# A change to a kernel

A Trainium2 kernel in Tile. Each change is traced through the code before it is run; then its result is given, and at the end why.

## The inputs

From the reference program:

~~~python
D_MODEL = 2048
BATCH = 1
SEQ = 256
DEPTH = 1
DEC_BATCH = 8
DEC_SEQ = 4
PAST_LEN = 2048
PAGE_SIZE = 128
D_CONV = D_MODEL // 2
CONV_A_WIDTH = 3
N_HEADS = 8
HEAD_DIM = 128
D_GDN = N_HEADS * HEAD_DIM
GDN_CONV_WIDTH = 4
CHUNK = 64
D_FF = 4 * D_MODEL
ALPHA = (2 * DEPTH) ** 0.25
BETA_INIT = (8 * DEPTH) ** -0.25
LN_EPS = 1e-5
NORM_EPS = 1e-6
SPLITS = (D_CONV, D_CONV, D_CONV, D_GDN, D_GDN, D_GDN, D_GDN, N_HEADS, N_HEADS, D_MODEL, D_MODEL)
D_PROJ = sum(SPLITS)
kernel_name = 'hybrid_shortconv_gdn_deepnorm_step'
_drawn_inputs = setup_inputs
def setup_inputs(seed: int = 0) -> dict:
    key = jax.random.key(seed)
    ks = jax.random.split(key, 24)
    f32 = jnp.float32
    nrm = lambda k, shape, s: jax.random.normal(k, shape, f32) * s
    col_scale = jnp.concatenate([
        jnp.ones((2 * D_CONV,), f32), jnp.full((D_CONV,), BETA_INIT, f32),
        jnp.ones((2 * D_GDN,), f32), jnp.full((D_GDN,), BETA_INIT, f32),
        jnp.ones((D_GDN + 2 * N_HEADS + 2 * D_MODEL,), f32)])
    dt = jnp.exp(jax.random.uniform(ks[5], (DEPTH, N_HEADS), f32, np.log(1e-3), np.log(1e-1)))
    return {
        'x_prompt': nrm(ks[0], (BATCH, SEQ, D_MODEL), 1.0),
        'x_sample': nrm(ks[1], (DEC_BATCH, DEC_SEQ, D_MODEL), 1.0),
        'state_conv_a': nrm(ks[2], (DEPTH, DEC_BATCH, CONV_A_WIDTH - 1, D_CONV), 1.0),
        'state_gdn_conv': nrm(ks[3], (DEPTH, DEC_BATCH, GDN_CONV_WIDTH - 1, 3 * D_GDN), 1.0),
        'state_gdn': nrm(ks[4], (DEPTH, DEC_BATCH, N_HEADS, HEAD_DIM, HEAD_DIM), 0.1),
        'w_in': nrm(ks[6], (DEPTH, D_MODEL, D_PROJ), D_MODEL ** -0.5) * col_scale,
        'conv_a_w': nrm(ks[7], (DEPTH, CONV_A_WIDTH, D_CONV), CONV_A_WIDTH ** -0.5),
        'gdn_conv_w': nrm(ks[8], (DEPTH, GDN_CONV_WIDTH, 3 * D_GDN), GDN_CONV_WIDTH ** -0.5),
        'a_log': jnp.log(jax.random.uniform(ks[9], (DEPTH, N_HEADS), f32, 1.0, 16.0)),
        'dt_bias': dt + jnp.log(-jnp.expm1(-dt)),
        'gdn_norm_w': 1.0 + nrm(ks[10], (DEPTH, HEAD_DIM), 0.02),
        'w_a_out': nrm(ks[11], (DEPTH, D_CONV, D_MODEL), BETA_INIT * D_CONV ** -0.5),
        'w_b_out': nrm(ks[12], (DEPTH, D_GDN, D_MODEL), BETA_INIT * D_GDN ** -0.5),
        'w_o': nrm(ks[13], (DEPTH, D_MODEL, D_MODEL), BETA_INIT * D_MODEL ** -0.5),
        'ln1_g': 1.0 + nrm(ks[14], (DEPTH, D_MODEL), 0.02),
        'ln1_b': nrm(ks[15], (DEPTH, D_MODEL), 0.02),
        'w_up': nrm(ks[16], (DEPTH, D_MODEL, D_FF), BETA_INIT * D_MODEL ** -0.5),
        'w_down': nrm(ks[17], (DEPTH, D_FF, D_MODEL), BETA_INIT * D_FF ** -0.5),
        'ln2_g': 1.0 + nrm(ks[18], (DEPTH, D_MODEL), 0.02),
        'ln2_b': nrm(ks[19], (DEPTH, D_MODEL), 0.02),
    }
def setup_inputs(seed=0):
    import zlib
    import numpy as np
    out = dict(_drawn_inputs(seed))
    spreads = {}
    factors = {'gdn_norm_w': 32.5, 'ln1_g': 7.372, 'ln1_b': 7.294, 'ln2_g': 8.091, 'ln2_b': 8.28}
    for name, (base, spread) in spreads.items():
        noise = np.random.default_rng([zlib.crc32(name.encode()), seed]).standard_normal(out[name].shape)
        drawn = base * np.exp(spread * noise) if base else spread * noise
        out[name] = __import__('jax').numpy.asarray(drawn.astype(out[name].dtype))
    for name, factor in factors.items():
        out[name] = (out[name] * factor).astype(out[name].dtype)
    return out
~~~

## The kernel

This version passes the check below. Parts that the changes do not touch are left out, as marked.

~~~python
from contextlib import ExitStack
import numpy as np
import concourse.bass as bass
import concourse.tile as tile
from concourse import mybir
from concourse._compat import with_exitstack
F32 = mybir.dt.float32
F32R = mybir.dt.float32r
I32 = mybir.dt.int32
AF = mybir.ActivationFunctionType
ALU = mybir.AluOpType
PSUM = bass.MemoryType.PSUM
P = 128
# ... lines 14 to 19 left out
H = 8
# ... lines 21 to 52 left out
    same = k // 4 == m // 4
# ... lines 54 to 89 left out
def hybrid_kernel(ctx: ExitStack, tc: tile.TileContext, A):
# ... lines 91 to 101 left out
    def nm(s):
        counter[0] += 1
        return f"{s}{counter[0]}"
    def gtile():
        n = nm("g")
        return gp.tile([P, 512], F32, tag="g", name=n)
    def bc(ap, n):
        sh = list(ap.shape)
        return ap.unsqueeze(len(sh)).to_broadcast(sh + [n])
    def bmid(ap, n):
        sh = list(ap.shape)
        return ap.unsqueeze(1).to_broadcast([sh[0], n] + sh[1:])
    act, dve, pe, gps, sp = nc.scalar, nc.vector, nc.tensor, nc.gpsimd, nc.sync
    def tt(out, a, b, op):
        dve.tensor_tensor(out=out, in0=a, in1=b, op=op)
    def stt(out, a, s, b, o0, o1):
        dve.scalar_tensor_tensor(out=out, in0=a, scalar=s, in1=b, op0=o0, op1=o1)
    MUL, ADD, SUB, MIN, MAX = ALU.mult, ALU.add, ALU.subtract, ALU.min, ALU.max
# ... lines 120 to 131 left out
    def load(i):
        if i >= len(blocks):
            return
        gi, r0, k0, _, _ = blocks[i]
        t = wp.tile([P, KB, GW], F32, tag="raw", name=nm("raw"))
# ... lines 137 to 140 left out
    def split_hi(i, step=KB):
        if i < len(blocks):
            his[i] = wp.tile([P, KB, GW], F32R, tag="hi", name=nm("hi"))
            for k in range(0, KB, step):
                act.copy(his[i][:, k:k + step], raw[i][:, k:k + step])
    def split_lo(i, step=KB):
        if i < len(blocks):
            los[i] = wp.tile([P, KB, GW], F32R, tag="lo", name=nm("lo"))
# ... lines 149 to 151 left out
    def matmuls(i):
        gi, r0, k0, first, last = blocks[i]
        if first:
            gi["ps"] = acp.tile([P, 2, 512], F32, tag="acc", name=nm("acc"))
# ... lines 156 to 161 left out
        for k in range(kb):
            for t in range(gi["cols"] // P):
# ... lines 164 to 167 left out
                st = first and k == 0
# ... lines 169 to 181 left out
    ao0 = ap_.tile([P, 2, H, NT], F32, tag="ao", name="ao0").rearrange("p a h t -> p (a h t)")
# ... lines 183 to 189 left out
    def msk(n):
        a, b = CI_AT[n]
        return ci[:, a:b]
# ... lines 193 to 205 left out
    gd = {}
    acts_x = lambda: (xh, xl)
    hooks = {}
    def conv_evac(sec, G, p):
        def piece(t):
            hh = 2 * p + t
            ti = sec * 8 + 4 * G + hh
            tl = {}
            def f(ps):
                gpool = gd["pool"]
                w1 = gpool.tile([P, 640], F32, tag="w1", name=nm("w1"), bufs=2)
# ... lines 217 to 219 left out
                gps.memset(pad[:, 0:3], 0.0)
                gps.tensor_copy(sm[:, :, 0:3], hw[:, ti, 0:24].rearrange("p (b j) -> p b j", j=3))
# ... lines 222 to 227 left out
                gps.tensor_copy(stB[:, ti, :].rearrange("p (g j) -> p g j", j=3),
                                pad[:, 256:319].rearrange("p (g s) -> p g s", s=7)[:, :, 0:3])
            def f2(ps):
                cv = tl["cv"]
                cs = cv[:, 259:315].rearrange("p (b s) -> p b s", s=7)[:, :, 0:4]
                if sec == 2:
                    act.activation(gd["v", G][:, hh // 2, :, hh % 2, :],
                                   cv[:, 0:NP_].rearrange("p (c x) -> p c x", c=4), AF.Silu)
                    act.activation(gd["vs", G][:, hh], cs, AF.Silu)
                else:
                    side_ = hh % 2 if sec == 1 else 1 - hh % 2
                    act.activation(gd["kq", G][:, hh, :, side_, :],
                                   cv[:, 0:NP_].rearrange("p (c x) -> p c x", c=4), AF.Silu)
                    act.activation(gd["kqs", G][:, 1 - sec, hh], cs, AF.Silu)
# ... lines 242 to 248 left out
    for G in range(2):
        mark["kqv", G] = len(blocks)
        for sec, c0 in ((1, C_K), (0, C_Q), (2, C_V)):
            for p in range(2):
                add_group(w_in, c0 + 512 * G + GW * p, 0, KT, acts_x, conv_evac(sec, G, p))
        mark["kqv_end", G] = len(blocks)
    def h_evac(p):
        def f(ps):
            hs = gd["pool"].tile([P, 2, NT], F32, tag="hs", name=nm("hs"))
            act.copy(hs, ps[:, :, 0:NT])
            gd["hs"] = hs
        return [f]
    def gc_evac(p):
        def f(ps):
            pool_ = gd["pool"]
            pc, cc = (pool_.tile([P, 640], F32, tag="w1", name=nm("w1"), bufs=2).rearrange("p (t c) -> p t c", t=2)
                      for _ in range(2))
            gd["pc"], gd["cc"] = pc, cc
            hs = gd["hs"]
            gps.memset(pc[:, :, 0:2], 0.0)
            tt(pc[:, :, 2:258], ps[:, :, 0:NP_], hs[:, :, 0:NP_], MUL)
            for t in range(2):
                sm = pc[:, t, 258:306].rearrange("p (b s) -> p b s", s=6)
                gps.tensor_copy(sm[:, :, 0:2], hwa[:, 2 * p + t, 0:16].rearrange("p (b j) -> p b j", j=2))
                tt(sm[:, :, 2:6], ps[:, t, NP_:NT].rearrange("p (b s) -> p b s", s=4),
                   hs[:, t, NP_:NT].rearrange("p (b s) -> p b s", s=4), MUL)
        def f2(ps):
            pc, cc = gd["pc"], gd["cc"]
            for t in range(2):
# ... lines 278 to 282 left out
                gps.tensor_copy(stA[:, ti, :].rearrange("p (g j) -> p g j", j=2),
                                pc[:, t, 256:310].rearrange("p (g s) -> p g s", s=6)[:, :, 0:2])
        return [f, f2]
    def gb_evac(p):
        def f(ps):
            cc = gd["cc"]
            tt(gd["ao"][:, 0, 2 * p:2 * p + 2, 0:NP_], ps[:, :, 0:NP_], cc[:, :, 0:NP_], MUL)
            for t in range(2):
                tt(gd["ao"][:, 0, 2 * p + t, NP_:NT].rearrange("p (b s) -> p b s", s=4),
# ... lines 292 to 299 left out
    def z_evac(p):
        def f(ps):
            sz = gd["pool"].tile([P, 2, NT], F32, tag="hs", name=nm("sz"))
            act.activation(sz, ps[:, :, 0:NT], AF.Silu)
            o = gd["ao"][:, 1, 2 * p:2 * p + 2, :]
# ... lines 305 to 310 left out
    def sig_evac(ps):
        sg = ph["pool"].tile([P, 2, NT], F32, tag="sg", name=nm("sg"), bufs=2)
# ... lines 313 to 318 left out
    def yb_evac(p):
        def f(ps):
# ... lines 321 to 324 left out
            t = ph["pool"].tile([P, 2, NT], F32, tag="yt", name=nm("yt"), bufs=2)
# ... lines 326 to 336 left out
    def wo_evac(p):
        q = slice(2 * p, 2 * p + 2)
        def resid(ps):
            pl = ph["pool"]
            if p == 0:
                ph["dl"] = pl.tile([P, KT, NX], F32R, tag="R3", name="dl")
                ph["dh"] = pl.tile([P, KT, NX], F32R, tag="R4", name="dh")
                t = ap_.tile([P, 2, H, NT], F32, tag="ao", name="lns").rearrange("p a h t -> p (a h) t")
# ... lines 345 to 350 left out
            ph["s"] = pl.tile([P, 2, NT], F32, tag="yt", name=nm("s"), bufs=2)
# ... lines 352 to 354 left out
            if p:
                tt(dd, dd, bmid(ph["c"], 2), SUB)
        def shift(ps):
            cps = gtile()
# ... lines 359 to 361 left out
            tt(dd, dd, bmid(ph["c"], 2), SUB)
        def scaled(ps):
            dd, qa, da = ph["s"], ph["qa"], ph["da"]
            sd = ph["pool"].tile([P, 2, NT], F32, tag="sg", name=nm("sd"), bufs=2)
# ... lines 366 to 370 left out
        def sums(ps):
# ... lines 372 to 375 left out
            else:
                s2 = ph["pool"].tile([P, 2, NT], F32, tag="sg", name=nm("sq"), bufs=2)
# ... lines 378 to 393 left out
    def norms(ps):
        qa, da = ph["qa"], ph["da"]
        s1, s2 = gtile(), gtile()
# ... lines 397 to 407 left out
    def residual1(p):
        tl = {}
        def f():
            _, _, av, nb = ph["ln"]
            q = slice(2 * p, 2 * p + 2)
            t = ph["pool"].tile([P, 2, NT], F32, tag="yt", name=nm("x1"), bufs=2)
            tt(t, ph["dh"][:, q, 0:NT], ph["dl"][:, q, 0:NT], ADD)
            tt(t, t, bmid(av, 2), MUL)
# ... lines 416 to 427 left out
    def up_evac(c, p):
        tl = {}
        def f(ps):
            pl = ph["pool"]
            _, _, av, nb = ph["ln"]
            if p == 0:
                ph["hh"] = xp.tile([P, KT, NT], F32R, tag="XH", name=nm("hh"))
                ph["hl"] = xp.tile([P, KT, NT], F32R, tag="XL", name=nm("hl"))
            s = slice(2 * p, 2 * p + 2)
            r = pl.tile([P, 2, NT], F32, tag="sg", name=nm("r"), bufs=2)
            q = pl.tile([P, 2, NT], F32, tag="yt", name=nm("r2"), bufs=2)
            w = pl.tile([P, 2, 2], F32, tag="w2", name=nm("w2"), bufs=2)
            act.copy(w, ps[:, :, NT:NX])
            tt(q, ps[:, :, 0:NT], bmid(av, 2), MUL)
# ... lines 442 to 451 left out
    def down_evac(c, p):
# ... lines 453 to 455 left out
        if c == 3:
# ... lines 457 to 459 left out
            def rest(ps):
                for g in hold:
                    for _ in g:
# ... lines 463 to 470 left out
    def collect(ps):
# ... lines 472 to 477 left out
        act.copy(R[:, 1, :, 3:5], bc(ones[:, 0:2], 2))
        act.mul(R[:, 1, :, 5], ones[:, 0:2], 0.0)
    def tail_consts():
# ... lines 481 to 484 left out
        gps.dma_start(ph["g2"][:, 1024:D], A["ln2_g"][:, 1024:D].to_broadcast([P, D - 1024]))
        gps.dma_start(ph["b0"], A["ln2_b"][:, 1024:1536].to_broadcast([P, 512]))
        gps.dma_start(ph["late"], A["cf"][:, NL:])
        for j in range(4):
            for t, n in (("gs", "ln2_g"), ("bs", "ln2_b")):
                row = A[n].rearrange("o (k j f) -> o k j f", j=4, f=P)[:, :, j, :]
                gps.dma_start(ph[t][32 * j:32 * j + 32, :].rearrange("p (k f) -> p k f", k=4),
                              row.to_broadcast([32, 4, P]))
    def tail_tiles():
        pl = ph["pool"]
        g4 = pl.tile([P, D + 512], F32R, tag="R4", name="g4")
        ph["m5"], ph["st5"] = g4[0:6, 0:D], g4[0:6, D:D + 512]
        r5 = pl.tile([P, KT * NX], F32, tag="R3", name="r5")
# ... lines 498 to 504 left out
        sp.dma_start(r5[0:3, 0:D], A["ln2_g"].to_broadcast([3, D]))
        sp.dma_start(r5[3:6, 0:D], A["ln2_b"].to_broadcast([3, D]))
        sp.dma_start(ph["g2f"], A["ln2_g"][:, 0:1024].rearrange("o (k p) -> p (o k)", p=P))
        gps.memset(ph["fin"][:, :, 0], 15.0 * P)
# ... lines 509 to 516 left out
    def turned(k, record=None):
        if k == 0:
            ph["Y"] = ap_.tile([P, 2, D], F32, tag="ao", name="Y")
        a, Y = ph["acc"], ph["Y"]
        gv = gtile()[:, 0:256].rearrange("p (b c) -> p b c", b=2)
# ... lines 522 to 525 left out
        def scaled():
            c = slice(P * k, P * k + P)
            tt(Y[:, :, c], gv, bmid(ph["g2"][:, c], 2), MUL)
# ... lines 529 to 534 left out
    def sample_tile(w):
# ... lines 536 to 539 left out
        g2 = gtile()[:, 0:P]
# ... lines 541 to 552 left out
    def final(ps):
# ... lines 554 to 567 left out
        def widen(n, b):
            if n not in wide:
                wide[n] = acp.tile([P, 2, 512], F32, tag="acc", name=nm("acc"))
# ... lines 571 to 577 left out
        act.copy(R[:, 0, :, 3:5], bc(sd, 2))
        m = mv[:, :, 0]
        dve.tensor_scalar(out=R[:, 0, :, 0:2], in0=bc(m, 2), scalar1=-1.0, scalar2=None, op0=MUL)
# ... lines 581 to 584 left out
        pr = [gtile() for _ in range(2)]
        def rows_of(s_):
            for b in range(2):
                pe.transpose(pr[s_][0:6, b * P:b * P + P], R[:, s_, b, :].bitcast(F32), ident)
            act.copy(ph["st5"][:, 256 * s_:256 * s_ + 256], pr[s_][0:6, 0:256])
        rows_of(0)
        stt(r, m, -1.0, rs, MUL, MUL)
        stt(R[:, 1, :, 0:2], bc(m, 2), -1.0, bc(rs, 2), MUL, MUL)
# ... lines 593 to 610 left out
        def rank_tile(b, n):
            t = gtile()
            rank(t, 1, b, n, True)
            return t
        pq = gtile()
        pe.matmul(pq[:, 0:2], cst("quart"), mq, start=True, stop=True)
# ... lines 617 to 620 left out
        tt(dv, mq[:, 0:1], pq[:, 0:1], SUB)
        tt(dv, dv, dv, MUL)
        dve.tensor_copy(me, pq[:, 0:2])
# ... lines 624 to 626 left out
        pq2 = gtile()
# ... lines 628 to 635 left out
        gps.tensor_tensor(out=ph["gs"], in0=ph["gs"], in1=ph["bs"], op=ADD)
        act.mul(Ys, Ys, qs)
        gps.tensor_tensor(out=Ys, in0=Ys, in1=ph["gs"], op=ADD)
# ... lines 639 to 665 left out
    def busy(n):
        wps = gtile()
        for _ in range(n):
# ... lines 669 to 684 left out
    gps.tensor_copy(tx.tile([P, 1], F32, name="seen"), xr[1][:, 1, 511:512])
    for g in range(4):
        c, c2 = slice(768 * g, 768 * g + 768), slice(256 * g, 256 * g + 256)
        gps.dma_start(hwr[28 * g:28 * g + 24, :], A["state_gdn_conv"][0].rearrange("b j c -> (b j) c")[:, c])
        gps.dma_start(hwr[28 * g + 24:28 * g + 28, :], A["gdn_conv_w"][0][:, c])
        gps.dma_start(har[19 * g:19 * g + 16, :], A["state_conv_a"][0].rearrange("b j c -> (b j) c")[:, c2])
        gps.dma_start(har[19 * g + 16:19 * g + 19, :], A["conv_a_w"][0][:, c2])
    lnr = tx.tile([33, P], F32, name="lnr")
    gps.memset(epsc[:, 0:1], LN_EPS)
    gps.memset(epsc[:, 1:2], NORM_EPS)
    gps.memset(epsc[:, 2:3], 1.28e-10)
    def x_tile(k):
        i, kk = k // 4, k % 4
        g = gtile()
# ... lines 699 to 703 left out
    def hist_tiles():
        g = gtile()
        for u in range(4):
            pe.transpose(g[:, u * 112:u * 112 + 112], hwr[:, u * P:(u + 1) * P], ident[0:112, 0:112])
        g2 = gtile()
# ... lines 709 to 718 left out
    G_ = {}
    def gates():
        wba = gd["pool"].tile([P, KT, 32], F32R, tag="S0", name="wba")
        act.copy(wba[:, :, 0:16], wbar)
        tt(wba[:, :, 16:32], wbar, wba[:, :, 0:16], SUB)
        for _ in range(3):
            yield
        gb = gtile()
# ... lines 727 to 733 left out
        ba = gd["pool"].tile([P, 2, NT], F32, tag="hs", name="ba")[0:32, 0, :]
        act.copy(ba, gb[0:32, 0:NT])
        yield
        gt = gtile()
# ... lines 738 to 751 left out
        tt(u, bs[:, :, 8:16], bmid(arow[:, 1, :], 3), ADD)
# ... lines 753 to 756 left out
        stt(e, w, 1.0, e, SUB, SUB)
        act.activation(w, w, AF.Ln)
        tt(w, w, e, SUB)
        stt(w, u, 0.0, w, MAX, ADD)
        stt(g, w, -1.0, bmid(ea, 3), MUL, MUL)
        g2 = cp.tile([P, 2, 8, 2], F32, name="g2")
        tt(g2, bc(g[:, 0:2, :], 2), cst("hmask").unsqueeze(1).unsqueeze(1).to_broadcast([P, 2, 8, 2]), MUL)
        gm = cp.tile([P, 8, 8], F32, name="gm")
        tt(gm, bmid(g[:, 2, :], 8), bc(cst("bm3"), 8), MUL)
        for _ in range(3):
            yield
        q = gtile()
        gp_ = g[:, 0:2, :]
        pe.matmul(q[:, 0:16], cst("lcum"), gp_, start=True, stop=True)
        pe.matmul(q[:, 16:32], cst("lrem"), gp_, start=True, stop=True)
        pe.matmul(q[:, 32:64], ones, g2.rearrange("p a b c -> p (a b c)"), start=True, stop=True)
        pe.matmul(q[:, 64:128], ones, gm.rearrange("p a b -> p (a b)"), start=True, stop=True)
        pe.matmul(q[:, 128:136], cst("lcums"), g[:, 2, :], start=True, stop=True)
        pe.matmul(q[:, 136:144], cst("lrems"), g[:, 2, :], start=True, stop=True)
        pe.matmul(q[:, 144:160], cst("lsp"), be[:, 2, :, :], start=True, stop=True)
        ge = cp.tile([P, 96], F32, name="gexp")
        qt = cp.tile([P, 6, 2, 8], F32, name="qt")
        act.activation(qt[:, 0:2], q[:, 0:32].rearrange("p (q b h) -> p q b h", q=2, b=2), AF.Exp)
        act.activation(ge, q[:, 32:128], AF.Exp)
        act.mul(qt[:, 2], q[:, 0:16].rearrange("p (b h) -> p b h", b=2), -1.0)
        act.mul(qt[:, 3], qt[:, 0], -1.0)
        act.copy(qt[:, 4:6], be[:, 0:2].rearrange("p b q h -> p q b h"))
        gpt = cp.tile([P, 6, 4, 4], F32, name="gpt")
        gsw = cp.tile([P, 4, 4], F32, name="gsw")
        qv = qt.rearrange("p q b (r a) -> p a q b r", a=2)
        gv = gpt.rearrange("p q (b s) r -> p s q b r", s=2)
        gw = gsw.rearrange("p (b s) r -> p s b r", s=2)
        for half in range(2):
            src = slice(64 * half, 64 * half + 64)
            for par in range(2):
                gps.tensor_copy(gv[64 * par:64 * par + 64, half], qv[src, par])
                gps.tensor_copy(gw[64 - 64 * par:128 - 64 * par, half], qv[src, par, 0])
        srep = cp.tile([P, 2, 8], F32, name="srep")
        act.activation(srep[:, 0], q[:, 136:144], AF.Exp)
        act.copy(srep[:, 1], q[:, 144:152])
        s4 = cp.tile([P, 4, 8], F32, name="s4")
        s1 = cp.tile([P, 4, 2], F32, name="s1")
        tt(s4, q[:, 128:160].rearrange("p (q h) -> p q h", h=8), bmid(cst("sel"), 4), MUL)
        dve.tensor_reduce(out=s1.rearrange("p a b -> p (a b)"), in_=s4.rearrange("p q (g h) -> p (q g) h", h=4),
                          axis=mybir.AxisListType.X, op=ADD)
        sx = cp.tile([P, 4, 2], F32, name="sx")
        act.activation(sx[:, 0:2, :], s1[:, 0:2, :], AF.Exp)
        dve.tensor_scalar(out=sx[:, 2, :], in0=sx[:, 0, :], scalar1=-1.0, scalar2=None, op0=MUL)
        dve.tensor_scalar(out=sx[:, 3, :], in0=s1[:, 0, :], scalar1=-1.0, scalar2=None, op0=MUL)
        G_.update(srep=srep, eg=gpt[:, 0], kd=gpt[:, 1], ngc=gpt[:, 2], neg=gpt[:, 3], beta=gpt[:, 4], g=gpt[:, 5], egs=gsw,
                  egl=ge[:, 0:32].rearrange("p (b h c) -> p b h c", b=2, c=2),
                  egls=ge[:, 32:96].rearrange("p (b h) -> p b h", b=8),
                  s_g=s1[:, 3, :], s_beta=s1[:, 2, :], s_eg=sx[:, 0, :], s_kd=sx[:, 1, :],
                  s_neg=sx[:, 2, :], s_ngc=sx[:, 3, :])
        yield
    def four(ap):
        return ap.rearrange("p (h t) -> p h t", h=4).unsqueeze(2).to_broadcast([P, 4, 4, 32])
    def gdn(G):
        pl = gd["pool"]
        hs = slice(4 * G, 4 * G + 4)
        pr = slice(2 * G, 2 * G + 2)
        kq, kqs, vf, vfs = gd["kq", G], gd["kqs", G], gd["v", G], gd["vs", G]
        S0 = pl.tile([P, 4, 8, P], F32, tag="S0", name=nm("S0"))
        for hh in range(4):
            gps.dma_start(S0[:, hh], A["state_gdn"][0, :, 4 * G + hh].rearrange("b d e -> d b e"))
        def T(shape, tag):
            return pl.tile(shape, F32, tag=tag, name=nm(tag))
        def qc(ap):
            return ap.rearrange("p c r -> p (c r)")
        b4 = T([P, 1152], "b4")
        Es, Ts, Xs, nMs, aTs, Us, vs, vns, junk2 = (b4[:, P * u:P * u + P] for u in range(9))
        kqm = b4.rearrange("p (a x) -> p a x", a=2)
        sqr = T([P, 1024], "vmh")
# ... lines 830 to 846 stand in the diff
            for hh in range(4):
                pe.transpose(kv[:, hh, :], kq[:, hh, c].rearrange("p s x -> p (s x)"), ident)
# ... lines 849 to 855 stand in the diff
        tt(gl, bc(G_["g"][:, :, pr], 64),
           cst("lc").unsqueeze(1).unsqueeze(1).to_broadcast([P, 4, 2, 64]), MUL)
# ... lines 858 to 864 stand in the diff
        gps.tensor_copy(wide, four(kst))
        yield
        ktr = gtile()
        for hh in range(4):
            pe.transpose(ktr[:, hh * P:hh * P + P], rep4[:, hh * P:hh * P + P], ident)
        kr = T([P, 4, P], "kr")
        for u in range(2):
            act.activation(junk, sp2[:, u * P:u * P + P], AF.Square, accum_out=ss[:, 16 + u:17 + u])
        act.copy(kr, ktr.rearrange("p (h d) -> p h d", h=4))
        act.activation(sqr[:, 0:512], ktr, AF.Square)
        dve.tensor_reduce(out=ss[:, 18:22], in_=sqr[:, 0:512].rearrange("p (h d) -> p h d", h=4),
                          axis=mybir.AxisListType.X, op=ADD)
        yield
        glf = gl.rearrange("p c r x -> p (c r x)")
        glx = pl.tile([P, 2, 512], F32R, tag="vml", name=nm("glx"))
        act.copy(glx[:, 0], glf)
        tt(glx[:, 1], glf, glx[:, 0], SUB)
        yield
        yield
        gr = gtile()
        for u in range(2):
            pe.matmul(gr, hmr, glx[:, u], start=(u == 0), stop=(u == 1))
        nr = T([P, 22], "nr")
        rn = T([P, 22], "rn")
# ... lines 889 to 899 stand in the diff
        srk, snk = rn[:, 16:17], nr[:, 16:17]
        tt(rsc, G_["srep"][:, :, hs], bmid(rn[:, 18:22], 2), MUL)
        tt(sc[:, 1:2], G_["s_beta"][:, G:G + 1], srk, MUL)
        stt(sc[:, 2:3], sc[:, 1:2], -1.0, srk, MUL, MUL)
        E = T([P, 4, 2, 64], "E")
        tt(E, gr.rearrange("p (c r x) -> p c r x", c=4, r=2), bc(G_["ngc"][:, :, pr], 64), ADD)
        Ef = E.rearrange("p c r x -> p (c r) x")
        tt(Ef, Ef, bmid(cst("mbias"), 8), ADD)
# ... lines 908 to 914 stand in the diff
            for hh in range(4):
                par = hh % 2
# ... lines 917 to 923 stand in the diff
        U = T([P, 8, 64], "U")
# ... lines 925 to 934 stand in the diff
        u8 = sqr[:, 64:128].rearrange("p (q j) -> p q j", q=8)
        t8 = sqr[:, 128:192].rearrange("p (q j) -> p q j", q=8)
        i8 = cst("i8")
        tt(Tm, nM, bmid(cst("mask8"), 8), MUL)
        dve.tensor_reduce(out=n8, in_=Tm.rearrange("p q (b j) -> p q j b", b=8), axis=mybir.AxisListType.X, op=ADD)
        tt(n8, n8, bmid(cst("i8u"), 8), MUL)
        tt(n8, n8, bmid(i8, 8), ADD)
        tt(X.rearrange("p q (k j) -> p q k j", k=8), n8.unsqueeze(2).to_broadcast([P, 8, 8, 8]),
           i8.unsqueeze(1).unsqueeze(3).to_broadcast([P, 8, 8, 8]), MUL)
        Xf = X.rearrange("p q c -> p (q c)")
        mx = pl.tile([P, 2, 512], F32R, tag="vml", name=nm("mx"))
        kso = T([P, 2, P], "kso")
        pk = gtile()
        def spread_kq(p):
            for par in range(2):
                for u in range(2):
                    gps.tensor_copy(kqm[:, par, 32 * u:32 * u + 544].rearrange("p (b x) -> p b x", x=68)[:, :, 0:4],
                                    kqs[:, u, 2 * p + par])
        def states_of(p):
            o = pk[:, p * P:p * P + P]
            for b in range(8):
                for par in range(2):
                    pe.matmul(o[rows[par]], kqm[:, par, 64 * b:64 * b + 64], S0[:, 2 * p + par, b, :],
                              start=(b == 0), stop=(b == 7))
            for par in range(2):
# ... lines 960 to 970 stand in the diff
        gps.tensor_tensor(out=mx[:, 1], in0=Xf, in1=mx[:, 0], op=SUB)
        yield
        yield
        n88 = gtile()
        for u in range(2):
            pe.matmul(n88, bo8, mx[:, u], start=(u == 0), stop=(u == 1))
        nb = n88.rearrange("p (q k j) -> p q k j", q=8, k=8)
        dve.tensor_copy(u8, bmid(i8, 8))
        for j in range(1, 8):
            tt(t8[:, :, 0:j + 1], u8[:, :, 0:j + 1], nb[:, :, 0:j + 1, j], MUL)
            dve.tensor_reduce(out=u8[:, :, j], in_=t8[:, :, 0:j + 1], axis=mybir.AxisListType.X, op=ADD)
# ... lines 982 to 1006 stand in the diff
            gps.tensor_tensor(out=S0[:, hh], in0=S0[:, hh], in1=bc(G_["egls"][:, :, 4 * G + hh], P), op=MUL)
        kr3 = pl.tile([P, 4, P], F32R, tag="kr3", name=nm("kr3"))
        def lows(out, src, side_):
            hi = pl.tile([P, 4, P], F32R, tag="gl", name=nm("hi4"))
            act.copy(hi, src)
            stt(out, hi, cst("nlow")[:, side_:side_ + 1], src, MUL, ADD)
        def sample():
            sp1 = gtile()
            pe.matmul(sp1[:, 0:128], kst, kst, start=True, stop=True)
            pe.matmul(sp1[:, 128:256], kst, qst, start=True, stop=True)
            pe.matmul(sp1[:, 256:384], G_["s_g"][:, G:G + 1].to_broadcast([P, P]), cst("l4"), start=True, stop=True)
            pe.transpose(sp1[:, 384:512], vfs.rearrange("p h b t -> p (h b t)"), ident)
            stt(Es, sp1[:, 256:384], G_["s_ngc"][:, G:G + 1], cst("mbias4"), ADD, ADD)
            act.activation(Es, Es, AF.Exp)
            act.mul(vs, sp1[:, 384:512], snk)
            gps.tensor_tensor(out=kr, in0=kr, in1=bc(rsc[:, 0], P), op=MUL)
            stt(nMs, sp1[:, 0:128], sc[:, 2:3], Es, MUL, MUL)
            stt(aTs, sp1[:, 128:256], srk, Es, MUL, MUL)
            tt(Us, nMs, cst("mask1s"), MUL)
            tt(Us, Us, ident, ADD)
            dve.transpose(out=Ts, in_=Us)
            yield
            yield
            for hh in range(2):
                decay(hh)
            pxs = gtile()
            pe.matmul(pxs[:, 0:P], nMs, Ts, start=True, stop=True)
            act.copy(Xs, pxs[:, 0:P])
            stt(vs, kso[:, 0, :], G_["s_neg"][:, G:G + 1], vs, MUL, ADD)
            act.mul(osm, kso[:, 1, :], G_["s_eg"][:, G:G + 1])
            yield
            for hh in range(2, 4):
                decay(hh)
            pqs = gtile()
            pe.matmul(pqs[:, 0:P], Xs, Us, start=True, stop=True)
            dve.copy_predicated(Us, msk("s"), pqs[:, 0:P])
            lows(kr3, kr, 0)
            yield
            act.copy(wide, four(Us))
            yield
            pv_ = gtile()
            pe.matmul(pv_[:, 0:P], Us, vs, start=True, stop=True)
            act.mul(vns, pv_[:, 0:P], sc[:, 1:2])
            vtr = gtile()
            for hh in range(4):
# ... lines 1052 to 1058 stand in the diff
            pe.matmul(po[:, 0:P], aTs, vns, start=True, stop=True)
            tt(osm, osm, po[:, 0:P], ADD)
            done.append(1)
            vm = {}
            def spread(hh):
                if hh < 4:
                    vm[hh] = pl.tile([P, 8, P], F32R, tag=("vmh", "vml")[hh % 2], name=nm("vm"))
                    gps.tensor_tensor(out=vm[hh], in0=bmid(v3[:, hh], 8), in1=bc(cst("bmask"), P), op=MUL)
            spread(0)
            yield
            for hh in range(4):
                spread(hh + 1)
                if hh:
                    store(hh - 1)
                yield
                for j in range(2):
                    pn = gtile()
                    pe.matmul(pn, kr3[:, hh], vm[hh][:, 4 * j:4 * j + 4, :], start=True, stop=True)
                    sv = S0[:, hh, 4 * j:4 * j + 4, :]
                    tt(sv, sv, pn.rearrange("p (b e) -> p b e", b=4), ADD)
            yield
            store(3)
        def store(hh):
            gps.dma_start(A["new_gdn_sample"][0, :, 4 * G + hh].rearrange("b d e -> d b e"), S0[:, hh])
        while cur[0] < mark["kqv_end", G] + 3:
            yield
        aux.append(sample())
        v = T([P, 4, 2, P], "v")
        for u in range(2):
            vt = gtile()
            for w in range(4):
                pe.transpose(vt[:, w * P:(w + 1) * P], vf[:, w % 2, 2 * u + w // 2].rearrange("p a x -> p (a x)"), ident)
            tt(v[:, 2 * u:2 * u + 2].rearrange("p c r x -> p (c r) x"), vt.rearrange("p (q x) -> p q x", q=4),
               bc(nr[:, 4 * u:4 * u + 4], P), MUL)
        yield
        S = T([P, 4, P], "E")
        o = T([P, 4, 2, P], "xt")
        for c in range(4):
            blk, half = c // 2, c % 2
            if c:
                p1 = gtile().rearrange("p (h x) -> p h x", h=4)
                for hh in range(4):
                    pe.matmul(p1[:, hh, :], kq[:, hh, c].rearrange("p s x -> p (s x)"), S[:, hh, :],
                              start=True, stop=True)
                for hh in range(4):
                    r = rows[hh % 2]
                    stt(v[r, c, hh // 2, :], p1[r, hh, :], G_["neg"][r, c, 2 * G + hh // 2:2 * G + hh // 2 + 1],
# ... lines 1106 to 1137 stand in the diff
        gps.dma_start(A["new_gdn_prompt"][0, 0, hs].rearrange("h d e -> d h e"), S)
        while not done:
            yield
        so = T([P, 9], "so")
        of = o.rearrange("p c r x -> p (c r) x")
        for q in range(8):
            act.activation(junk2, of[:, q, :], AF.Square, accum_out=so[:, q:q + 1])
        act.activation(junk2, osm, AF.Square, accum_out=so[:, 8:9])
        yield
        sq9 = T([P, 9], "sq9")
        act.mul(sq9[:, 0:8], ss[:, 8:16], 1.28e-4)
        act.mul(sq9[:, 8:9], ss[:, 17:18], 1.28e-4)
        stt(so, so, 1.0 / P, sq9, MUL, ADD)
        act.activation(so, so, AF.Sqrt, bias=epsc[:, 2:3])
        dve.reciprocal(out=so, in_=so)
        tt(of, of, bc(so[:, 0:8], P), MUL)
        act.mul(osm, osm, so[:, 8:9])
        yield
        yield
        for u in range(2):
            pt = gtile()
            for w in range(4):
# ... lines 1160 to 1167 stand in the diff
        act.copy(gd["ao"][:, 1, hs, NP_:NT], pt[:, 0:P].rearrange("p (h t) -> p h t", h=4))
        yield
    def states():
        while cur[0] < mark["z"]:
            yield
        tags = ["gl", "vmh", "vml"]
        for src, n, npr, ntl, prompt, sample in (
                (stB, 27, 3, 24, A["new_gdn_conv_prompt"][0, 0], A["new_gdn_conv_sample"][0]),
                (stA, 18, 2, 8, A["new_conv_a_prompt"][0, 0], A["new_conv_a_sample"][0])):
            for q0 in range(0, ntl // 4, 4):
                nq = min(4, ntl // 4 - q0)
                pt = gtile()
                st = gd["pool"].tile([P, 512], F32, tag=tags.pop(), name=nm("st"))
                for q in range(nq):
                    t = 4 * (q0 + q)
                    pe.transpose(pt[0:4 * n, q * P:(q + 1) * P], src[:, t:t + 4, :].rearrange("p t r -> p (t r)"),
                                 ident)
                act.copy(st[0:4 * n, 0:nq * P], pt[0:4 * n, 0:nq * P])
                for u in range(4):
                    so = st[n * u:n * u + n, 0:nq * P].rearrange("r (q c) -> r q c", c=P)
                    for dst, r in ((prompt, slice(0, npr)), (sample.rearrange("b j c -> (b j) c"), slice(npr, n))):
                        d = dst.rearrange("r (q u c) -> r q u c", u=4, c=P)
                        gps.dma_start(d[:, q0:q0 + nq, u, :], so[r])
                yield
    def side():
        yield from gates()
        for G in range(2):
            while cur[0] < mark["kqv", G] + 20 or aux:
                yield
            yield from gdn(G)
        aux.append(states())
    cur = [0]
    aux = []
    his[0] = wp.tile([P, KB, GW], F32R, tag="hi", name=nm("hi"))
    los[0] = wp.tile([P, KB, GW], F32R, tag="lo", name=nm("lo"))
    t = raw.pop(0)
    hl0 = his[0], los[0]
    def first_split(k):
        act.copy(hl0[0][:, k], t[:, k])
        tt(hl0[1][:, k], t[:, k], hl0[0][:, k], SUB)
    def split_part(i, h):
        if not h:
            his[i] = wp.tile([P, KB, GW], F32R, tag="hi", name=nm("hi"))
            los[i] = wp.tile([P, KB, GW], F32R, tag="lo", name=nm("lo"))
        k = slice(2 * h, 2 * h + 2)
        act.copy(his[i][:, k], raw[i][:, k])
        tt(los[i][:, k], raw[i][:, k], his[i][:, k], SUB)
        if h:
            raw.pop(i)
    def X(k):
        return lambda: x_tile(k)
    def S(i, h):
        return lambda: split_part(i, h)
    def F(k):
        return lambda: first_split(k)
    for k in range(KB):
        x_tile(k)
    busy(6)
    for k in range(KB):
        first_split(k)
    plan = [[[], [], [X(4)], [X(5)], [X(6), S(1, 0)], [X(7), S(1, 1)]],
            [[X(8)], [X(9)], [X(10)], [X(11)], [S(2, 0)], [S(2, 1)]],
            [[X(12)], [X(13)], [X(14)], [X(15)], [S(3, 0)], [S(3, 1)]]]
    for i in range(3):
        fill.extend(plan[i])
        matmuls(i)
        if i == 0:
            load(4)
            sp.dma_start(lnr[0:16, :], A["ln1_g"].rearrange("o (k p) -> (o k) p", p=P))
            sp.dma_start(lnr[16:32, :], A["ln1_b"].rearrange("o (k p) -> (o k) p", p=P))
            sp.dma_start(lnr[32:33, :], A["gdn_norm_w"])
        load(i + 5)
        if i == 0:
            sp.dma_start(wbar, w_in[:, C_BA:C_BA + 16].rearrange("(k p) c -> p k c", p=P))
            sp.dma_start(cfe, A["cf"][:, NE:NL])
        if i == 1:
            sp.dma_start(cf[:, 128:], A["cf"][:, 128:NE])
            sp.dma_start(ci, A["ci"])
            sp.dma_start(arow[:, 0, :], A["a_log"].to_broadcast([P, 8]))
            sp.dma_start(arow[:, 1, :], A["dt_bias"].to_broadcast([P, 8]))
# ... lines 1248 to 1256 left out
    for i in range(3, len(blocks)):
        cur[0] = i
        split_hi(i + AHEAD)
        if i == 4:
# ... lines 1261 to 1264 left out
            gd["pool"] = gpool
            for G in range(2):
                gd["kq", G] = gpool.tile([P, 4, 4, 2, 64], F32, tag="kq", name=f"kq{G}", bufs=2)
                gd["kqs", G] = gpool.tile([P, 2, 4, 8, 4], F32, tag="kqs", name=f"kqs{G}", bufs=2)
                gd["v", G] = gpool.tile([P, 2, 4, 2, 64], F32, tag="vf", name=f"vf{G}")
                gd["vs", G] = gpool.tile([P, 4, 8, 4], F32, tag="vfs", name=f"vfs{G}")
        if i > 5 and sgen:
            if i == mark["merge"]:
                for _ in sgen:
# ... lines 1274 to 1279 left out
            if i == mark["conv"] + 1:
                gd["ao"] = ap_.tile([P, 2, H, NT], F32, tag="ao", name="ao")
# ... lines 1282 to 1284 left out
        if i == mark["merge"]:
            gcm.__exit__(None, None, None)
            p3 = pool("p3")
            ph["pool"] = p3
            r1 = p3.tile([P, KT, NT], F32R, tag="R1", name="ahl")
            r4 = p3.tile([P, KT, NX], F32R, tag="R4", name="ohl")
            ph["mg"] = p3.tile([P, KT, NX], F32, tag="R3", name="mg")[:, :, 0:NT]
            def halves(key, r, src):
                for q in range(2):
                    s = slice(4 * q, 4 * q + 4)
                    s8 = slice(8 + 4 * q, 12 + 4 * q)
                    act.copy(r[:, s, 0:NT], src[:, s, :])
                    tt(r[:, s8, 0:NT], src[:, s, :], r[:, s, 0:NT], SUB)
                ph[key + "h"], ph[key + "l"] = r[:, 0:8, :], r[:, 8:16, :]
            halves("a", r1, gd["ao"][:, 0])
            at(i + 9, lambda: halves("o", r4, gd["ao"][:, 1]))
# ... lines 1301 to 1332 left out
~~~

## The check

Each version is built for the chip and then run in the instruction-level simulator with its race detector on. The run must end, and the outputs must be finite and agree with the reference within bounds. A version can fail by a data race, a semaphore race, a deadlock, NaN or inf, wrong values, a read of memory that it has not written, or a refusal by the build. The simulator fills memory that was never written with NaN and refuses most reads of bytes that still belong to an earlier tile. Tile gives a tile its slot at its first write; tiles of one tag take their slots in the order in which the code first writes them, while other ready work may be reordered; a deadlock over slots is found when the kernel is built.

## Change 1, to the kernel above

~~~diff
--- before.py
+++ after.py
@@ -830,17 +830,18 @@
         rep4 = sqr[:, 512:1024]
         junk = sqr[:, 192:320]
         wide = rep4.rearrange("p (h q t) -> p h q t", h=4, q=4)
-        U128 = T([P, 8, P], "U128")
-        aT = T([P, 8, P], "aT")
+        aT = T([P, 8, 64], "aT")
+        turn = T([P, 4, 64], "turn")
         gps.memset(kqm, 0.0)
-        for z in (U128, aT):
-            gps.memset(z, 0.0)
         gl = T([P, 4, 2, 64], "gl")
         ss = T([P, 22], "ss")
         red = T([P, 4, 4], "red")
         kdec = T([P, 4, 2, P], "kdec")
         kst, qst = (kqs[:, u].rearrange("p h b t -> p (h b t)") for u in range(2))
         rows = (slice(0, 64), slice(64, 128))
+        def other(out, src):
+            for par in range(2):
+                gps.tensor_copy(out[rows[1 - par]], src[rows[par]])
         for c in range(4):
             kt = gtile()
             kv = kt.rearrange("p (h c) -> p h c", h=4)
@@ -849,7 +850,8 @@
             s2 = sqr[:, 512 * (c % 2):512 * (c % 2) + 512].rearrange("p (h c) -> p h c", h=4)
             act.activation(s2, kv, AF.Square)
             for par in range(2):
-                act.copy(kdec[rows[par], c], kv[rows[par], par::2, :])
+                act.copy(kdec[rows[par], c, 0], kv[rows[par], par, :])
+                act.copy(kdec[rows[1 - par], c, 1], kv[rows[par], 2 + par, :])
             dve.tensor_reduce(out=red[:, c, :], in_=s2, axis=mybir.AxisListType.X, op=ADD)
             if c % 2:
                 yield
@@ -858,7 +860,8 @@
         ssv = ss[:, 0:16].rearrange("p (a c r) -> p a c r", a=2, c=4)
         for par in range(2):
             act.copy(ssv[rows[par], 0], red[rows[par], :, par::2])
-            act.copy(ssv[rows[par], 1], red[rows[par], :, 1 - par::2])
+            for p in range(2):
+                act.copy(ssv[rows[par], 1, :, 1 - par ^ p], red[rows[par], :, 1 - par + 2 * p])
         sp2 = gtile()
         pe.transpose(sp2[:, 0:128], kst, ident)
         pe.transpose(sp2[:, 128:256], qst, ident)
@@ -889,11 +892,14 @@
         act.activation(nr, ss, AF.Sqrt, bias=epsc[:, 1:2])
         dve.reciprocal(out=rn, in_=nr)
         rk = rn[:, 0:8].rearrange("p (c r) -> p c r", c=4)
-        kdr = T([P, 4, 2], "kdr")
-        brk = T([P, 4, 2], "brk")
+        kdb = T([P, 2, 4, 2], "kdb")
+        kbt = T([P, 2, 4, 2], "kbt")
+        kdr, brk = kdb[:, 0], kdb[:, 1]
         nbr = T([P, 4, 2], "nbr")
         tt(kdr, G_["kd"][:, :, pr], rk, MUL)
         tt(brk, G_["beta"][:, :, pr], rk, MUL)
+        gps.tensor_copy(kbt[:, :, :, 0], kdb[:, :, :, 0])
+        other(kbt[:, :, :, 1], kdb[:, :, :, 1])
         stt(nbr, brk, -1.0, rk, MUL, MUL)
         sc = T([P, 4], "sc")
         rsc = T([P, 2, 4], "rsc")
@@ -908,7 +914,7 @@
         yield
         act.activation(Ef, Ef, AF.Exp)
         kdf = kdec.rearrange("p c r x -> p (c r) x")
-        tt(kdf, kdf, bc(qc(kdr), P), MUL)
+        tt(kdf, kdf, bc(qc(kbt[:, 0]), P), MUL)
         yield
         kkp, kqp = gtile(), gtile()
         for c in range(4):
@@ -917,7 +923,7 @@
                 q = (c * 2 + hh // 2) * 64
                 ks_ = kq[:, hh, c, par, :]
                 pe.matmul(kkp[rows[par], q:q + 64], ks_, ks_, start=True, stop=True)
-                pe.matmul(kqp[rows[par], q:q + 64], ks_, kq[:, hh, c, 1 - par, :], start=True, stop=True)
+                pe.matmul(kqp[rows[par ^ hh // 2], q:q + 64], ks_, kq[:, hh, c, 1 - par, :], start=True, stop=True)
         nM = T([P, 8, 64], "gl")
         xt = T([P, 2, 8, 64], "xt")
         X, Tm = xt[:, 0], xt[:, 1]
@@ -925,10 +931,11 @@
         tt(nM, Ef, bc(qc(nbr), 64), MUL)
         tt(nM, kkp.rearrange("p (q c) -> p q c", c=64), nM, MUL)
         tt(Ef, Ef, bc(rn[:, 0:8], 64), MUL)
-        for par in range(2):
-            tt(aT[rows[par], :, 64 - 64 * par:128 - 64 * par],
-               kqp[rows[par]].rearrange("p (q c) -> p q c", c=64), Ef[rows[par]], MUL)
-        yield
+        other(turn, Ef[:, 1::2])
+        kq8 = kqp.rearrange("p (q c) -> p q c", c=64)
+        tt(aT[:, 0::2], kq8[:, 0::2], Ef[:, 0::2], MUL)
+        yield
+        tt(aT[:, 1::2], kq8[:, 1::2], turn, MUL)
         yield
         Uf, Tf = U.rearrange("p q c -> p (q c)"), Tm.rearrange("p q c -> p (q c)")
         n8 = sqr[:, 0:64].rearrange("p (q j) -> p q j", q=8)
@@ -960,11 +967,19 @@
                 hh = 2 * p + par
                 for u in range(2):
                     act.copy(kso[32 * hh:32 * hh + 32, u, :], o[64 * par + 32 * u:64 * par + 32 * u + 32, :])
-        def pairs(out, a, b):
+        def two():
+            return [gtile()[:, 0:256].rearrange("p (q c) -> p q c", c=64) for _ in range(2)]
+        def first(out, a, b):
             for q in range(8):
                 for par in range(2):
                     r = rows[par]
-                    pe.matmul(out[r, q * 64:q * 64 + 64], a[r, q, :], b[r, q, :], start=True, stop=True)
+                    pe.matmul(out[q % 2][rows[par ^ q % 2], q // 2, :], a[r, q, :], b[r, q, :], start=True, stop=True)
+        def second(out, a, b, bo):
+            for q in range(8):
+                for par in range(2):
+                    r = rows[par ^ q % 2]
+                    pe.matmul(out[q % 2][rows[par], q // 2, :], a[r, q, :], bo[r, q // 2, :] if q % 2 else b[r, q, :],
+                              start=True, stop=True)
         yield
         spread_kq(0)
         act.copy(mx[:, 0], Xf)
@@ -982,25 +997,27 @@
         tt(U.rearrange("p q (b j) -> p q b j", b=8), u8.unsqueeze(2).to_broadcast([P, 8, 8, 8]),
            cst("mask8").rearrange("p (b j) -> p b j", b=8).unsqueeze(1).to_broadcast([P, 8, 8, 8]), MUL)
         dve.transpose(out=Tf, in_=Uf)
+        other(turn, U[:, 1::2])
         for _ in range(3):
             yield
         for s in (8, 16, 32):
-            px = gtile()
-            pairs(px, nM, Tm)
-            act.copy(X, px.rearrange("p (q c) -> p q c", c=64))
-            yield
-            pq = gtile()
-            pairs(pq, X, U)
-            dve.copy_predicated(U, bmid(msk(s), 8), pq.rearrange("p (q c) -> p q c", c=64))
+            px = two()
+            first(px, nM, Tm)
+            for u in range(2):
+                act.copy(X[:, u::2], px[u])
+            yield
+            pq = two()
+            second(pq, X, U, turn)
+            for u in range(2):
+                dve.copy_predicated(U[:, u::2], bmid(msk(s), 4), pq[u])
             if s < 32:
                 dve.transpose(out=Tf, in_=Uf)
+                other(turn, U[:, 1::2])
             if s < 32:
                 states_of(s // 16)
             if s < 16:
                 spread_kq(1)
             yield
-        for par in range(2):
-            act.copy(U128[rows[par], :, 64 * par:64 * par + 64], U[rows[par]])
         osm = T([P, P], "osm")
         done = []
         def decay(hh):
@@ -1052,7 +1069,7 @@
                 pe.matmul(vtr[:, hh * P:hh * P + P], rep4[:, hh * P:hh * P + P], vs, start=True, stop=True)
             vr = sqr[:, 0:512].rearrange("p (h d) -> p h d", h=4)
             tt(vr, vtr.rearrange("p (h d) -> p h d", h=4), bc(rsc[:, 1], P), MUL)
-            v3 = pl.tile([P, 4, P], F32R, tag="U", name=nm("v3"))
+            v3 = pl.tile([P, 4, P], F32R, tag="v3", name=nm("v3"))
             lows(v3, vr, 1)
             yield
             po = gtile()
@@ -1106,32 +1123,42 @@
                         v[r, c, hh // 2, :], MUL, ADD)
                 for par in range(2):
                     r = rows[1 - par]
-                    tt(o[r, c], p1[r, par::2, :], bc(G_["egs"][r, c, pr], P), MUL)
+                    for p in range(2):
+                        tt(o[r, c, par ^ p], p1[r, par + 2 * p, :],
+                           G_["egs"][r, c, 2 * G + p:2 * G + p + 1].to_broadcast([64, P]), MUL)
                 yield
-            p2 = gtile()
+            p2 = [gtile()[:, 0:P] for _ in range(2)]
             for p in range(2):
-                pe.matmul(p2[:, p * P:(p + 1) * P], U128[:, 2 * c + p, :], v[:, c, p, :], start=True, stop=True)
-            tt(v[:, c], p2[:, 0:256].rearrange("p (r x) -> p r x", r=2), bc(brk[:, c, :], P), MUL)
+                for par in range(2):
+                    r = rows[par]
+                    pe.matmul(p2[p][rows[par ^ p]], U[r, 2 * c + p, :], v[r, c, p, :], start=True, stop=True)
+            for p in range(2):
+                tt(v[:, c, p], p2[p], kbt[:, 1, c, p:p + 1].to_broadcast([P, P]), MUL)
             yield
             if c == 0 or G == 0:
                 yield
-            p3, p4 = [gtile()[:, 0:256].rearrange("p (h c) -> p h c", h=2) for _ in range(2)], gtile()
-            for hh in range(4):
-                r = rows[hh % 2]
-                pe.matmul(p3[hh % 2][:, hh // 2, :], kdec[r, c, hh // 2, :], v[r, c, hh // 2, :],
-                          start=True, stop=True)
+            p3 = [gtile().rearrange("p (h c) -> p h c", h=4) for _ in range(2)]
             for p in range(2):
-                pe.matmul(p4[:, p * P:(p + 1) * P], aT[:, 2 * c + p, :], v[:, c, p, :], start=True, stop=True)
-            p4v = p4[:, 0:256].rearrange("p (r x) -> p r x", r=2)
+                for b in range(2):
+                    r = rows[b]
+                    pe.matmul(p3[b][:, p, :], kdec[r, c, p, :], v[r, c, p, :], start=True, stop=True)
+            for p in range(2):
+                for b in range(2):
+                    r = rows[b]
+                    pe.matmul(p3[b][rows[1 - (b ^ p)], 2, :], aT[r, 2 * c + p, :], v[r, c, p, :],
+                              start=True, stop=True)
             if c == 0:
-                for par in range(2):
-                    act.copy(S[:, par::2, :], p3[par])
-                act.copy(o[:, c], p4v)
+                act.copy(S[:, 0::3, :], p3[0][:, 0:2])
+                for p in range(2):
+                    act.copy(S[:, 2 - p, :], p3[1][:, 1 - p])
+                for b in range(2):
+                    act.copy(o[:, c, b], p3[b][:, 2])
             else:
                 for hh in range(4):
                     stt(S[:, hh, :], S[:, hh, :], G_["egl"][:, blk, 4 * G + hh, half:half + 1],
-                        p3[hh % 2][:, hh // 2, :], MUL, ADD)
-                tt(o[:, c], o[:, c], p4v, ADD)
+                        p3[hh % 2 ^ hh // 2][:, hh // 2, :], MUL, ADD)
+                for b in range(2):
+                    tt(o[:, c, b], o[:, c, b], p3[b][:, 2], ADD)
             yield
             if G == 0:
                 yield
@@ -1160,8 +1187,9 @@
                 pe.transpose(pt[:, w * P:(w + 1) * P], of[:, 4 * u + w, :], ident)
             pv = pt.rearrange("p (c r s x) -> p s c r x", c=2, r=2, s=2)
             for par in range(2):
-                act.copy(gd["ao"][:, 1, 4 * G + par:4 * G + 4:2, P * u:P * u + P].rearrange("p r (c x) -> p c r x", c=2),
-                         pv[:, 1 - par])
+                for p in range(2):
+                    act.copy(gd["ao"][:, 1, 4 * G + par + 2 * p, P * u:P * u + P].rearrange("p (c x) -> p c x", c=2),
+                             pv[:, 1 - par, :, par ^ p])
         yield
         pt = gtile()
         pe.transpose(pt[:, 0:P], osm, ident)
~~~

### Trace

**Step 1, the hunks.**
- 830: `U128` and its zeroing go. `aT` becomes [P,8,64], `turn` [P,4,64] is new, and `other` is a GpSimd half-swap copy.
- 849: `kdec[..., 1]` is stored with its halves swapped.
- 858: query sums go to slot `1 - par ^ p`.
- 889: `kdb`/`kbt` replace the `kdr`/`brk` tiles. `kbt` has pair 1 swapped.
- 908: `kdf` is scaled by `kbt[:, 0]`.
- 917: `kqp` output rows become `rows[par ^ hh // 2]`.
- 925: `aT` is built in two multiplies, the odd one using `turn`.
- 960, 982: `pairs` becomes `first`/`second` over two PSUM tiles each. `turn` is refilled from `U`.
- 1052: `v3` moves from tag "U" to its own tag.
- 1106: the scan uses `p2` (two banks) and `p3` (two banks, now holding p4's work).
- 1160: the output copy picks slot `par ^ p`.

**Step 2, keys.** In `f2`, `side_ = hh % 2 if sec == 1 else 1 - hh % 2`, so head hh=2p+par has K on rows[par] and Q on rows[1-par]. The transpose `kv` keeps this. `kdec[rows[par], c, 0]` takes head par. `kdec[rows[1 - par], c, 1]` takes head 2+par from rows[par], so pair 1 is swapped. May ScalarE shift partitions? The existing `act.copy(kso[32 * hh:...], o[64 * par + 32 * u:...])` already does: hh=2, par=0, u=0 goes from 0 to 64. Both halves of both slots are written.

**Step 3, scales.** `kdr, brk = kdb[:, 0], kdb[:, 1]` are written by VectorE at natural rows. `kbt[:, :, :, 0]` is copied straight and `other(kbt[:, :, :, 1], ...)` fills rows 64-127 from 0-63 and the reverse. All 16 columns on 128 partitions are written before `tt(kdf, ...)`. GpSimd already moves halves in `gates` (`gw[64 - 64 * par:...]`), and every operand is SBUF. `nbr` still uses natural `brk`, matching natural `nM`.

**Step 4, aT.** For p=0, `kqp` rows[par] hold head par's product. For p=1 it is written to rows[1-par]. `Ef` is natural and already multiplied by `rn` when `other(turn, Ef[:, 1::2])` reads it. `turn` rows[1-par] then hold head 2+par, matching `kq8[:, 1::2]`. The even and odd writes cover all of `aT`, so the lost memset exposes nothing. Each multiply has a single PSUM input.

**Step 5, the inverse.** `first`, q=0: rows[par] to px[0] rows[par]. q=1: rows[par] to px[1] rows[1-par]. q=7: px[1][.., 3] swapped. `act.copy(X[:, u::2], px[u])` leaves odd X swapped. `second`, q=1: r=rows[par^1], lhsT X[r], rhs `turn[r, 0]`, output rows[par]. Both operands sit on the same partitions and U returns to natural rows.
Is `turn` stale? It is filled after the initial U and after the s=8 and s=16 updates. The s=32 trip reads the s=16 fill, and nothing reads it afterwards. `bmid(msk(s), 4)` is [P,4,64], the shape of `U[:, u::2]` and `pq[u]`.

**Step 6, PSUM row tiles.** The Trainium skill says two TensorE writes from different row tiles of one tiling mode into one bank and quadrant, with nothing ordering them, raise a collision, while different quadrants run clean. In p3[b] every matmul contracts rows[b], so one row half owns the bank. No quadrant sees two row tiles; that is why the results were split across two tiles.

**Step 7, the scan.** `v` starts natural, and for c=1..3 `stt` updates it at rows[par] from `p1[r, hh, :]`. `p2[p][rows[par ^ p]]` swaps pair 1, and `kbt[:, 1, c, p:p + 1]` is swapped alike. After that v[:, c, 1] at rows[b] is head 3-b, as in `kdec` and `aT`.
p3[0][:,0:2] hold heads 0 and 3, p3[1][:,0:2] heads 1 and 2. At c=0, `S[:, 0::3]` gets 0 and 3; `S[:, 2 - p]` from `p3[1][:, 1 - p]` gives S2 from slot 1 and S1 from slot 0. Later, `hh % 2 ^ hh // 2` is 0,1,1,0 for hh=0..3: correct.
Each p3 matmul has `start=True`. A later start clears bits over the bank, but nothing accumulates and data stays, so the earlier columns survive.

**Step 8, o.** p3[b] column 2: p=0 goes to rows[1-b], head b; p=1 goes to rows[1-(b^1)]=rows[b], head 3-b. It lands in `o[:, c, b]`. The carry writes head par+2p to rows[1-par], slot par^p: head b gives slot b; head 3-b (par=1-b, p=1) gives rows[b], slot b. They agree, and all rows and slots are written.
In 858, `1 - par ^ p` parses as (1-par)^p and takes head 1-par+2p on rows[par]: the same map. The final copy reads half 1-par, slot par^p, for head 4G+par+2p: the same.

**Step 9, slots and space.** U now lives through the scan; leaving `v3` in tag "U" would have tied it to that, and the new tag avoids it. `E`/`S` and `xt`/`o` share tags as before: Ef's last read is the copy into `turn`, X's last read is the s=32 `second`; both precede the scan.
Bytes per partition: U128 −4096, aT −2048, turn +1024, v3 +2048, small tiles about +64. The pool shrinks.
PSUM "g": at s=16, `pk` is held while px[0] and px[1] interleave, so three slots are needed; pq then reuses px slots, whose ScalarE reads do not depend on pq. The `gp` slot count is in left-out lines. p3 and p4 named three tiles before and the scan now names two.

**Step 10, weighing.** Every swapped quantity (kdec, kbt, aT, v, X, turn) meets a partner swapped the same way, and the o map agrees in its three places. The riskiest new access is the crossed write `out[q % 2][rows[par ^ q % 2], ...]`, closed by giving odd q its own bank through `two()`. What remains open is the unseen slot count for "g". The forecast is a pass.

Verdict before the run: it passes the check (chance of passing: 82 in 100).

### Result

The version passed the check. It also gave the right result on a Trainium2 chip.

## Why change 1 passed

A near version failed with a data race:

~~~text
PsumBankConflict: PSUM bank conflict (core 0): PE WRITE(g206_1903) and the earlier PE WRITE(g206_1903) both use PSUM bank 7, partitions 64-95, and nothing orders them: the earlier instruction is PE instruction #1059 and engine PE is only synchronized with PE instructions through #985. PSUM collision: two Tensor Engine matmuls from different row tiles (stationary operands at SBUF partitions 64 and 0, tiling mode 64x64) write the same PSUM bank quadrant (partitions 64-127 and 64-127) without ordering. The PE array runs different row tiles of one tiling mode concurrently; on trn2 this is NRT error 1004 (PSUM_COLLISION) at 4 or more fp32 columns per matmul and silently wrong sums at 1-2 columns. [cut]
~~~

From that version to this one (the hunks that bear on the fault; 2 others are left out):

~~~diff
--- before.py
+++ after.py
@@ -967,14 +968,16 @@
                 for u in range(2):
                     act.copy(kso[32 * hh:32 * hh + 32, u, :], o[64 * par + 32 * u:64 * par + 32 * u + 32, :])
+        def two():
+            return [gtile()[:, 0:256].rearrange("p (q c) -> p q c", c=64) for _ in range(2)]
         def first(out, a, b):
             for q in range(8):
                 for par in range(2):
                     r = rows[par]
-                    pe.matmul(out[rows[par ^ q % 2], q * 64:q * 64 + 64], a[r, q, :], b[r, q, :], start=True, stop=True)
+                    pe.matmul(out[q % 2][rows[par ^ q % 2], q // 2, :], a[r, q, :], b[r, q, :], start=True, stop=True)
         def second(out, a, b, bo):
             for q in range(8):
                 for par in range(2):
                     r = rows[par ^ q % 2]
-                    pe.matmul(out[rows[par], q * 64:q * 64 + 64], a[r, q, :], bo[r, q // 2, :] if q % 2 else b[r, q, :],
+                    pe.matmul(out[q % 2][rows[par], q // 2, :], a[r, q, :], bo[r, q // 2, :] if q % 2 else b[r, q, :],
                               start=True, stop=True)
         yield
@@ -999,11 +1002,13 @@
             yield
         for s in (8, 16, 32):
-            px = gtile()
+            px = two()
             first(px, nM, Tm)
-            act.copy(X, px.rearrange("p (q c) -> p q c", c=64))
-            yield
-            pq = gtile()
+            for u in range(2):
+                act.copy(X[:, u::2], px[u])
+            yield
+            pq = two()
             second(pq, X, U, turn)
-            dve.copy_predicated(U, bmid(msk(s), 8), pq.rearrange("p (q c) -> p q c", c=64))
+            for u in range(2):
+                dve.copy_predicated(U[:, u::2], bmid(msk(s), 4), pq[u])
             if s < 32:
                 dve.transpose(out=Tf, in_=Uf)
@@ -1119,17 +1124,19 @@
                 for par in range(2):
                     r = rows[1 - par]
-                    tt(o[r, c], p1[r, par::2, :], bc(G_["egs"][r, c, pr], P), MUL)
+                    for p in range(2):
+                        tt(o[r, c, par ^ p], p1[r, par + 2 * p, :],
+                           G_["egs"][r, c, 2 * G + p:2 * G + p + 1].to_broadcast([64, P]), MUL)
                 yield
-            p2 = gtile()
+            p2 = [gtile()[:, 0:P] for _ in range(2)]
             for p in range(2):
                 for par in range(2):
                     r = rows[par]
-                    pe.matmul(p2[rows[par ^ p], p * P:(p + 1) * P], U[r, 2 * c + p, :], v[r, c, p, :],
-                              start=True, stop=True)
-            tt(v[:, c], p2[:, 0:256].rearrange("p (r x) -> p r x", r=2), bc(kbt[:, 1, c, :], P), MUL)
+                    pe.matmul(p2[p][rows[par ^ p]], U[r, 2 * c + p, :], v[r, c, p, :], start=True, stop=True)
+            for p in range(2):
+                tt(v[:, c, p], p2[p], kbt[:, 1, c, p:p + 1].to_broadcast([P, P]), MUL)
             yield
             if c == 0 or G == 0:
                 yield
-            p3, p4 = [gtile()[:, 0:256].rearrange("p (h c) -> p h c", h=2) for _ in range(2)], gtile()
+            p3 = [gtile().rearrange("p (h c) -> p h c", h=4) for _ in range(2)]
             for p in range(2):
                 for b in range(2):
@@ -1139,16 +1146,18 @@
                 for b in range(2):
                     r = rows[b]
-                    pe.matmul(p4[rows[1 - (b ^ p)], p * P:(p + 1) * P], aT[r, 2 * c + p, :], v[r, c, p, :],
+                    pe.matmul(p3[b][rows[1 - (b ^ p)], 2, :], aT[r, 2 * c + p, :], v[r, c, p, :],
                               start=True, stop=True)
-            p4v = p4[:, 0:256].rearrange("p (r x) -> p r x", r=2)
             if c == 0:
-                act.copy(S[:, 0::3, :], p3[0])
-                act.copy(S[:, 1:3, :][:, ::-1, :], p3[1])
-                act.copy(o[:, c], p4v)
+                act.copy(S[:, 0::3, :], p3[0][:, 0:2])
+                for p in range(2):
+                    act.copy(S[:, 2 - p, :], p3[1][:, 1 - p])
+                for b in range(2):
+                    act.copy(o[:, c, b], p3[b][:, 2])
             else:
                 for hh in range(4):
                     stt(S[:, hh, :], S[:, hh, :], G_["egl"][:, blk, 4 * G + hh, half:half + 1],
                         p3[hh % 2 ^ hh // 2][:, hh // 2, :], MUL, ADD)
-                tt(o[:, c], o[:, c], p4v, ADD)
+                for b in range(2):
+                    tt(o[:, c, b], o[:, c, b], p3[b][:, 2], ADD)
             yield
             if G == 0:
~~~

The change crosses odd-q products to the other row half, so PSUM is where it could most easily break. `first` writes `out[q % 2][rows[par ^ q % 2], q // 2, :]`. Even q, uncrossed, and odd q, crossed, go to the two tiles of `two()`, so each bank quadrant sees one row tile. `p2[p]` splits the same way, and `p3[b]` contracts only `rows[b]`.

The near version kept one tile: `out[rows[par ^ q % 2], q * 64:q * 64 + 64]`. There q=0, par=1 (row tile 64) and q=1, par=0 (row tile 0) both write partitions 64-127 of one bank. That matches the message's "stationary operands at SBUF partitions 64 and 0, tiling mode 64x64". The message does not name the lines: `first` is likely, but the near version's `second`, `p2` and `p4` mix row tiles likewise.

The rule comes from the message and from the Trainium skill's PSUM page: row tiles of one tiling mode run concurrently and software must order their writes where they share a bank quadrant. The result was also right on the chip.

The head map holds too: the query sums, the carry into `o`, `p3[b][:, 2]` and the final copy all use the same slots.

The trace in hindsight. The forecast was right. Step 6 decided it. Its "different quadrants run clean" is not supported for this case: that measurement covers pairs of different engines. For row tiles the PSUM page quotes that they cannot access the same bank at once, and it measured only one shared quadrant; the checker's message flags the shared quadrant, and the chip run settles the split used here.

Step 9, "Ef's last read is the copy into `turn`": false, `tt(aT[:, 0::2], kq8[:, 0::2], Ef[:, 0::2], MUL)` comes later, still before the scan. Step 9, "the scan now names two": false, `p2` and `p3` name two each, four beside `p1`, as before (one plus three).

Step 9's "g" slot count rested on left-out lines; the pass settles it.

To carry over. When a change sends matmul results to the other partition half, list for each PSUM bank and quadrant the row tiles (stationary start partitions) that write it, and check that two different ones of one tiling mode never meet there unordered. Check also that every consumer uses the same swapped map.
